# Expert loop of the MoE stage: scatter of each expert's result deferred into the next trip, with the up-projection bias moved to the end of its accumulation

A Trainium2 kernel in raw Bass, reviewed for correctness before it was run.

## The reference

~~~python
import jax, jax.numpy as jnp
from jax import lax
import numpy as np
D_MODEL = 1024
BATCH = 1
SEQ = 256
DEPTH = 1
N_HEADS_ATTN = 8
HEAD_DIM = 64
ROPE_DIM = HEAD_DIM // 4
ROPE_THETA = 500000.0
N_HEADS_IDX = 8
IDX_DIM = 64
TOPK_MAX = 256
Q_BLOCK = 128
N_POOL_GROUPS = 4
POOL_GROUP_DIM = 64
POOL_WINDOWS = (2, 4, 8, 16)
N_MEM = 256
N_HEADS_MEM = 4
N_BRANCHES = 3
N_EXPERTS = 32
TOP_K = 4
D_EXPERT = D_MODEL
SWIGLU_ALPHA = 1.702
SWIGLU_LIMIT = 7.0
MOE_BLOCK = 128
EPS = 1e-6
ATTN_W = N_HEADS_ATTN * HEAD_DIM
POOL_W = N_POOL_GROUPS * POOL_GROUP_DIM
MEM_W = N_HEADS_MEM * HEAD_DIM
IDXQ_W = N_HEADS_IDX * IDX_DIM
IN_SPLITS = (ATTN_W, ATTN_W, ATTN_W, IDXQ_W, IDX_DIM, N_HEADS_IDX, POOL_W, MEM_W)
IN_W = sum(IN_SPLITS)
kernel_name = "hybrid_dsa_pool_memory_moe_block"
def rmsnorm(x, g):
    xf = x.astype(jnp.float32)
    y = xf * lax.rsqrt(jnp.mean(xf * xf, axis=-1, keepdims=True) + EPS)
    return (y * g.astype(jnp.float32)).astype(x.dtype)
def partial_rope(x, pos):
    half = ROPE_DIM // 2
    inv = jnp.power(jnp.float32(ROPE_THETA), -jnp.arange(half, dtype=jnp.float32) / half)
    ang = pos.astype(jnp.float32)[:, None] * inv[None, :]
    cos = jnp.cos(ang)[None, :, None, :]
    sin = jnp.sin(ang)[None, :, None, :]
    xr = x[..., :ROPE_DIM].astype(jnp.float32)
    x1, x2 = xr[..., :half], xr[..., half:]
    rot = jnp.concatenate([x1 * cos - x2 * sin, x2 * cos + x1 * sin], axis=-1).astype(x.dtype)
    return jnp.concatenate([rot, x[..., ROPE_DIM:]], axis=-1)
def dsa_attention(q, k, v, iq, ik, iw):
    B, S = q.shape[0], q.shape[1]
    n_top = min(TOPK_MAX, S // 4)
    nb = S // Q_BLOCK
    key_pos = jnp.arange(S, dtype=jnp.int32)
    gather = jax.vmap(lambda a, i: a[i])
    ikf = ik.astype(jnp.float32)
    def to_blocks(a):
        return jnp.moveaxis(a.reshape((B, nb, Q_BLOCK) + a.shape[2:]), 1, 0)
    def block(args):
        qb, iqb, iwb, start = args
        q_pos = start + jnp.arange(Q_BLOCK, dtype=jnp.int32)
        causal = key_pos[None, :] <= q_pos[:, None]
        sc = jnp.einsum('bqhd,bsd->bqhs', iqb.astype(jnp.float32), ikf) * (IDX_DIM ** -0.5)
        sc = jnp.einsum('bqhs,bqh->bqs', jax.nn.relu(sc), iwb.astype(jnp.float32))
        sc = jnp.where(causal[None], sc, -jnp.inf)
        _, sel = lax.top_k(sc, n_top)
        k_sel = gather(k, sel)
        v_sel = gather(v, sel)
        logits = jnp.einsum('bqhd,bqkhd->bhqk', qb, k_sel).astype(jnp.float32) * (HEAD_DIM ** -0.5)
        valid = sel <= q_pos[None, :, None]
        logits = jnp.where(valid[:, None], logits, -jnp.inf)
        p = jax.nn.softmax(logits, axis=-1).astype(v.dtype)
        return jnp.einsum('bhqk,bqkhd->bqhd', p, v_sel)
    starts = jnp.arange(nb, dtype=jnp.int32) * Q_BLOCK
    out = lax.map(block, (to_blocks(q), to_blocks(iq), to_blocks(iw), starts))
    return jnp.moveaxis(out, 0, 1).reshape(B, S, -1)
def multiscale_pool(u, w_group, scale):
    B, S = u.shape[0], u.shape[1]
    ug = u.reshape(B, S, N_POOL_GROUPS, POOL_GROUP_DIM)
    cs = jnp.cumsum(ug.astype(jnp.float32), axis=1)
    cs = jnp.concatenate([jnp.zeros_like(cs[:, :1]), cs], axis=1)
    t = jnp.arange(S, dtype=jnp.int32)[:, None]
    win = jnp.array(POOL_WINDOWS, dtype=jnp.int32)[None, :]
    lo = jnp.maximum(t + 1 - win, 0)
    g_idx = jnp.arange(N_POOL_GROUPS, dtype=jnp.int32)[None, :]
    win_sum = cs[:, 1:] - cs[:, lo, g_idx]
    cnt = (t + 1 - lo).astype(jnp.float32)[None, :, :, None]
    pooled = (win_sum / cnt - ug.astype(jnp.float32)).astype(u.dtype)
    mixed = jnp.einsum('bsgc,gcd->bsgd', pooled, w_group)
    return mixed.reshape(B, S, POOL_W) * scale
def memory_attention(qm, mem_n, w_mem_kv):
    B, S = qm.shape[0], qm.shape[1]
    M = mem_n.shape[1]
    kv = mem_n @ w_mem_kv
    km = kv[..., :MEM_W].reshape(B, M, N_HEADS_MEM, HEAD_DIM)
    vm = kv[..., MEM_W:].reshape(B, M, N_HEADS_MEM, HEAD_DIM)
    q = qm.reshape(B, S, N_HEADS_MEM, HEAD_DIM)
    logits = jnp.einsum('bshd,bmhd->bhsm', q, km).astype(jnp.float32) * (HEAD_DIM ** -0.5)
    p = jax.nn.softmax(logits, axis=-1).astype(vm.dtype)
    return jnp.einsum('bhsm,bmhd->bshd', p, vm).reshape(B, S, MEM_W)
def moe(xn, w_router, b_router, w_up, b_up, w_down, b_down):
    B, S, D = xn.shape
    N = B * S
    A = N * TOP_K
    xt = xn.reshape(N, D)
    logits = (xt @ w_router + b_router).astype(jnp.float32)
    top_val, top_idx = lax.top_k(logits, TOP_K)
    gate = jax.nn.softmax(top_val, axis=-1)
    e_flat = top_idx.reshape(A).astype(jnp.int32)
    tok_flat = jnp.repeat(jnp.arange(N, dtype=jnp.int32), TOP_K)
    g_flat = gate.reshape(A)
    order = jnp.argsort(e_flat)
    e_sorted = e_flat[order]
    counts = jnp.bincount(e_flat, length=N_EXPERTS).astype(jnp.int32)
    padded = ((counts + MOE_BLOCK - 1) // MOE_BLOCK) * MOE_BLOCK
    start = jnp.cumsum(counts) - counts
    pend = jnp.cumsum(padded)
    pstart = pend - padded
    dest = pstart[e_sorted] + (jnp.arange(A, dtype=jnp.int32) - start[e_sorted])
    n_rows = A + N_EXPERTS * MOE_BLOCK
    n_blocks = n_rows // MOE_BLOCK
    row_tok = jnp.full((n_rows,), N, jnp.int32).at[dest].set(tok_flat[order])
    row_gate = jnp.zeros((n_rows,), jnp.float32).at[dest].set(g_flat[order])
    block_e = jnp.minimum(
        jnp.searchsorted(pend, jnp.arange(n_blocks, dtype=jnp.int32) * MOE_BLOCK, side='right'),
        N_EXPERTS - 1).astype(jnp.int32)
    x_pad = jnp.concatenate([xt, jnp.zeros((1, D), xt.dtype)], axis=0)
    def expert_block(args):
        rows, e = args
        hb = x_pad[rows] @ w_up[e] + b_up[e]
        glu = jnp.minimum(hb[:, :D_EXPERT], SWIGLU_LIMIT)
        lin = jnp.clip(hb[:, D_EXPERT:], -SWIGLU_LIMIT, SWIGLU_LIMIT)
        act = glu * jax.nn.sigmoid(SWIGLU_ALPHA * glu) * (lin + 1.0)
        return act @ w_down[e] + b_down[e]
    y_rows = lax.map(expert_block, (row_tok.reshape(n_blocks, MOE_BLOCK), block_e)).reshape(n_rows, D)
    y = jnp.zeros((N + 1, D), jnp.float32).at[row_tok].add(row_gate[:, None] * y_rows.astype(jnp.float32))
    return y[:N].reshape(B, S, D).astype(xn.dtype)
def setup_inputs(seed: int = 0) -> dict:
    key = jax.random.key(seed)
    ks = jax.random.split(key, 24)
    f32 = jnp.float32
    L = DEPTH
    def nrm(k, shape, fan_in):
        return jax.random.normal(k, shape, f32) * (fan_in ** -0.5)
    def gain(k, shape):
        return 1.0 + 0.05 * jax.random.normal(k, shape, f32)
    def bias(k, shape, s=0.02):
        return s * jax.random.normal(k, shape, f32)
    return {
        "x": jax.random.normal(ks[0], (BATCH, SEQ, D_MODEL), f32),
        "mem": jax.random.normal(ks[1], (BATCH, N_MEM, D_MODEL), f32),
        "norm_mix_g": gain(ks[2], (L, D_MODEL)),
        "w_in": nrm(ks[3], (L, D_MODEL, IN_W), D_MODEL),
        "w_gate": nrm(ks[4], (L, D_MODEL, N_BRANCHES * D_MODEL), D_MODEL),
        "b_gate": bias(ks[5], (L, N_BRANCHES * D_MODEL)),
        "w_proj_attn": nrm(ks[6], (L, ATTN_W, D_MODEL), ATTN_W),
        "w_proj_pool": nrm(ks[7], (L, POOL_W, D_MODEL), POOL_W),
        "w_proj_mem": nrm(ks[8], (L, MEM_W, D_MODEL), MEM_W),
        "pool_w_group": nrm(ks[9], (L, N_POOL_GROUPS, POOL_GROUP_DIM, POOL_GROUP_DIM), POOL_GROUP_DIM),
        "pool_scale": gain(ks[10], (L, POOL_W)),
        "mem_norm_g": gain(ks[11], (L, D_MODEL)),
        "w_mem_kv": nrm(ks[12], (L, D_MODEL, 2 * MEM_W), D_MODEL),
        "w_out": nrm(ks[13], (L, D_MODEL, D_MODEL), D_MODEL),
        "norm_ffn_g": gain(ks[14], (L, D_MODEL)),
        "w_router": nrm(ks[15], (L, D_MODEL, N_EXPERTS), D_MODEL),
        "b_router": bias(ks[16], (L, N_EXPERTS), 0.01),
        "w_up": nrm(ks[17], (L, N_EXPERTS, D_MODEL, 2 * D_EXPERT), D_MODEL),
        "b_up": bias(ks[18], (L, N_EXPERTS, 2 * D_EXPERT)),
        "w_down": nrm(ks[19], (L, N_EXPERTS, D_EXPERT, D_MODEL), D_EXPERT),
        "b_down": bias(ks[20], (L, N_EXPERTS, D_MODEL)),
        "norm_final_g": gain(ks[21], (D_MODEL,)),
    }
def reference(x, mem, norm_mix_g, w_in, w_gate, b_gate, w_proj_attn, w_proj_pool, w_proj_mem,
              pool_w_group, pool_scale, mem_norm_g, w_mem_kv, w_out, norm_ffn_g,
              w_router, b_router, w_up, b_up, w_down, b_down, norm_final_g):
    B, S, D = x.shape
    pos = jnp.arange(S, dtype=jnp.int32)
    split_points = tuple(int(p) for p in np.cumsum(IN_SPLITS)[:-1])
    h = x
    for l in range(DEPTH):
        xn = rmsnorm(h, norm_mix_g[l])
        proj = xn @ w_in[l]
        q, k, v, iq, ik, iw, u, qm = jnp.split(proj, split_points, axis=-1)
        q = partial_rope(q.reshape(B, S, N_HEADS_ATTN, HEAD_DIM), pos)
        k = partial_rope(k.reshape(B, S, N_HEADS_ATTN, HEAD_DIM), pos)
        v = v.reshape(B, S, N_HEADS_ATTN, HEAD_DIM)
        iq = partial_rope(iq.reshape(B, S, N_HEADS_IDX, IDX_DIM), pos)
        ik = partial_rope(ik.reshape(B, S, 1, IDX_DIM), pos)[:, :, 0]
        iw = iw * (N_HEADS_IDX ** -0.5)
        y_attn = dsa_attention(q, k, v, iq, ik, iw)
        y_pool = multiscale_pool(u, pool_w_group[l], pool_scale[l])
        y_mem = memory_attention(qm, rmsnorm(mem, mem_norm_g[l]), w_mem_kv[l])
        gates = jax.nn.sigmoid(xn @ w_gate[l] + b_gate[l]).reshape(B, S, N_BRANCHES, D)
        merged = (gates[:, :, 0] * (y_attn @ w_proj_attn[l])
                  + gates[:, :, 1] * (y_pool @ w_proj_pool[l])
                  + gates[:, :, 2] * (y_mem @ w_proj_mem[l]))
        h = h + merged @ w_out[l]
        h = h + moe(rmsnorm(h, norm_ffn_g[l]), w_router[l], b_router[l], w_up[l], b_up[l],
                    w_down[l], b_down[l])
    return rmsnorm(h, norm_final_g)
_drawn_inputs = setup_inputs
def setup_inputs(seed=0):
    import zlib
    import numpy as np
    out = dict(_drawn_inputs(seed))
    spreads = {}
    factors = {'b_gate': 3.714, 'mem_norm_g': 3.436, 'b_up': 5.587, 'b_down': 6.378}
    for name, (base, spread) in spreads.items():
        noise = np.random.default_rng([zlib.crc32(name.encode()), seed]).standard_normal(out[name].shape)
        drawn = base * np.exp(spread * noise) if base else spread * noise
        out[name] = __import__('jax').numpy.asarray(drawn.astype(out[name].dtype))
    for name, factor in factors.items():
        out[name] = (out[name] * factor).astype(out[name].dtype)
    return out
~~~

## The kernel before

This version passed the check below.

Parts that the change does not touch are left out, as marked.

~~~python
from contextlib import ExitStack
import concourse.bass as bass
from concourse import mybir
F32 = mybir.dt.float32
BF16 = mybir.dt.bfloat16
I32 = mybir.dt.int32
ALU = mybir.AluOpType
ACT = mybir.ActivationFunctionType
AX = mybir.AxisListType
P = 128
S = 256
B = S // P
D = 1024
KC = D // P
M = 256
HEADS = 8
IHEADS = 8
MHEADS = 4
HD = 64
ROPE = 16
HALF = ROPE // 2
TOPK = S // 4
G = 4
NE = 32
TOP = 4
FE = 1024
EPS = 1e-6
ALPHA = 1.702
LIMIT = 7.0
SLOTS = 64
MAX_ROUNDS = S // SLOTS
BIG = 3.0e38
TAKEN = -3.4e38
UNSEL = -1.0e30
C_Q, C_K, C_V, C_IQ, C_IK, C_IW, C_U, C_QM = 0, 512, 1024, 1536, 2048, 2112, 2120, 2376
IN_W = 2632
A_W = C_QM - C_IK
GB = 2 * KC + 2
N_CONST = 9
RING_SLOTS = 6
RS = 4096
FRONT = ["A", "IQ", "Q", "K", "V", "QM", "KV", "G0", "G1", "G2", "G3", "G4", "G5", "PA", "PPM", "O0", "O1"]
UP_W = 2 * FE
UP_CHUNKS = D // P
DOWN_W = 2 * D
DOWN_SLOTS = FE // P // 2
DOWN0 = UP_CHUNKS * UP_W
def psum_jobs():
    jobs = [("gains", "dve")]
# ... lines 50 to 75 left out
JOBS = psum_jobs()
FILLED = {name: n + 1 for n, (name, _) in enumerate(JOBS)}
BANK = {name: n % 8 for n, (name, _) in enumerate(JOBS)}
OWNER = dict(JOBS)
EMPTIED = {}
# ... lines 81 to 83 left out
LAST_USE = {b: FILLED[b, 1] for b in ("A", "IQ", "Q", "K", "V")}
# ... lines 85 to 88 left out
def hybrid_layer_kernel(nc, x, mem, w_in, w_gate, w_proj_attn, w_proj_pool, w_proj_mem, gains, pool_w_group,
# ... lines 90 to 92 left out
    with ctx:
        def sb(name, shape, dt=F32):
            return ctx.enter_context(nc.sbuf_tensor(name, shape, dt))
        def sem(name):
            return ctx.enter_context(nc.semaphore(name))
        ring = sb("ring", [P, RING_SLOTS * RS])
        h_s = sb("h_s", [P, B, D])
        xn_area = sb("xn_area", [P, B, D])
        mem_s = sb("mem_s", [P, B, D])
# ... lines 102 to 174 left out
        b_rest = view(mem_s, 0, UP_W)
        b_part = misc[:, :].bitcast(BF16)
        b_mid = view(p_s, 0, 1024).bitcast(BF16)
        b_down_s = view(qT, 0, D)
        gf_bc = view(kT, 0, D)
        g2_bc = view(v_s, 0, D)
        glu = view(gate_area, 0, FE // 2)
        lin = view(gate_area, 512, FE // 2)
        sig = view(gate_area, 1024, FE // 2)
        act_s = view(gate_area, 1536, FE // 2)
        xeT = view(gate_area, 4096, KC, SLOTS)
        actT = view(gate_area, 4608, KC // 2, P)
        sel_slot = view(gate_area, 5120, B, SLOTS)
        put = view(gate_area, 5248, B, P)
        putT = view(gate_area, 5504, B, P)
        hot = view(gate_area, 5760, SLOTS // 2).bitcast(BF16)
        y_s = view(pT_s, 0, D)
        fin = mem_s
        psum = ctx.enter_context(nc.psum_tensor("psum", [P, 8, 512], F32))
# ... lines 194 to 201 left out
        got_block = [sem(f"got_block{i}") for i in range(RING_SLOTS)]
        got_up = [sem(f"got_up{i}") for i in range(UP_CHUNKS)]
        got_down = [sem(f"got_down{i}") for i in range(DOWN_SLOTS)]
        bank_filled = sem("bank_filled")
# ... lines 206 to 209 left out
        got_eps = sem("got_eps")
        inverse = sem("inverse")
        lin_ready = sem("lin_ready")
        squares = sem("squares")
        scaled = sem("scaled")
        roped = sem("roped")
        relu_ready = sem("relu_ready")
        relu_used = sem("relu_used")
        bias_ready = sem("bias_ready")
        max_ready = sem("max_ready")
        exp_ready = sem("exp_ready")
        p_ready = sem("p_ready")
        merged_ready = sem("merged_ready")
        parts_ready = sem("parts_ready")
        route_max = sem("route_max")
        route_exp = sem("route_exp")
        selected = sem("selected")
        weighted = sem("weighted")
        g_final = sem("g_final")
        route_done = sem("route_done")
        dve_own = sem("dve_own")
        act_own = sem("act_own")
        pool_own = sem("pool_own")
        slots_ready = sem("slots_ready")
        put_ready = sem("put_ready")
        gathered = sem("gathered")
        xe_ready = sem("xe_ready")
        put_turned = sem("put_turned")
        putT_ready = sem("putT_ready")
        up_used = sem("up_used")
        down_used = sem("down_used")
        glu_ready = sem("glu_ready")
        sig_ready = sem("sig_ready")
        act_ready = sem("act_ready")
        act_turned = sem("act_turned")
        actT_ready = sem("actT_ready")
        y_ready = sem("y_ready")
        put_done = sem("put_done")
        added = sem("added")
        stored = sem("stored")
        block = ctx.enter_context(nc.Block())
        def ring_block(n, cols):
            s = (n % RING_SLOTS) * RS
            return ring[:, s:s + KC * cols].rearrange("p (k n) -> p k n", n=cols)
        def rows(w):
            return w.rearrange("(k p) n -> p k n", p=P)
        def block_arrived(eng, name):
            n = FRONT.index(name)
            eng.wait_ge(got_block[n % RING_SLOTS], 16 * (n // RING_SLOTS + 1))
            return n
        def bank(name):
            return psum[:, BANK[name], :]
        def rounds_of(eng):
            return nc.values_load(rounds_i[0:1, 0:1], engines=[eng.engine], min_val=1, max_val=MAX_ROUNDS)
        @block.sync
        def _(sp):
            sp.dma_start(h_s[:], x.rearrange("a (b p) d -> p (a b) d", p=P)).then_inc(got_x, 16)
            win = rows(w_in[0])
            wgt = rows(w_gate[0])
# ... lines 269 to 275 left out
            for n, name in enumerate(FRONT):
                if n >= RING_SLOTS:
                    sp.wait_ge(bank_filled, LAST_USE[FRONT[n - RING_SLOTS]])
                for ap, at in src[name]:
                    k, cols = ap.shape[1], ap.shape[2]
                    s = (n % RING_SLOTS) * RS + at
                    dst = ring[:, s:s + k * cols].rearrange("p (k n) -> p k n", n=cols)
                    sp.dma_start(dst, ap).then_inc(got_block[n % RING_SLOTS], 16)
            def load_up(e, k):
# ... lines 285 to 292 left out
            last = {n % RING_SLOTS: LAST_USE[name] for n, name in enumerate(FRONT)}
            for k in range(UP_CHUNKS):
                sp.wait_ge(bank_filled, last[k // 2])
                load_up(0, k)
# ... lines 297 to 299 left out
            def expert_weights(e, i):
                for k in range(UP_CHUNKS):
                    sp.wait_ge(up_used, (i - 1) * UP_CHUNKS + k + 1)
                    load_up(e, k)
                for j in range(DOWN_SLOTS):
# ... lines 305 to 308 left out
            sp.wait_ge(route_done, 1)
            rounds = rounds_of(sp)
            with sp.If(rounds > 1):
                with sp.Fori(1, rounds) as r:
                    with sp.Fori(0, NE) as e:
                        expert_weights(e, r * NE + e)
            sp.wait_ge(stored, 16 * B)
        @block.gpsimd
        def _(pool):
# ... lines 318 to 324 left out
            def rotate(t, b, heads, last):
# ... lines 326 to 333 left out
                own[0] += 1
                nc.gpsimd.tensor_tensor(v[:, :, 0:ROPE], c, s, ALU.add).then_inc(roped, 1)
                last[0] += 1
                pool.wait_ge(roped, last[0])
# ... lines 338 to 347 left out
            pool.wait_ge(bank_filled, FILLED["x2T", 3])
            link(nc.gpsimd.tensor_copy(b_part[0:96, :], b_up_s[0:96, :]))
            link(nc.gpsimd.tensor_tensor(b_rest[0:96, :], b_up_s[0:96, :], b_part[0:96, :], ALU.subtract))
            link(nc.gpsimd.tensor_copy(b_mid[0:96, :], b_rest[0:96, :]))
            link(nc.gpsimd.tensor_tensor(b_rest[0:96, :], b_rest[0:96, :], b_mid[0:96, :], ALU.subtract))
            nc.gpsimd.tensor_copy(b_part[32:64, :], b_mid[32:64, :])
            nc.gpsimd.tensor_copy(b_part[64:96, :], b_rest[64:96, :]).then_inc(parts_ready, 1)
        @block.scalar
        def _(act):
# ... lines 357 to 381 left out
            act.wait_ge(got_eps, 1)
            link(rms_stats(h_s, 0, got_x, 16))
            nc.scalar.activation(st[:, 4:6], st[:, 0:2], ACT.Sqrt, bias=eps_s[:, 0:1], scale=1.0 / D)\
              .then_inc(squares, 1)
# ... lines 386 to 473 left out
            act.dma_start(g2_bc, norm_ffn_g.to_broadcast([P, D])).then_inc(got_late, 16)
            link(rms_stats(h_s, 16, dve_emptied, EMPTIED["out", B - 1, 1]))
            nc.scalar.activation(st[:, 20:22], st[:, 16:18], ACT.Sqrt, bias=eps_s[:, 0:1], scale=1.0 / D)\
              .then_inc(squares, 1)
            for j in range(4):
                copy(("x2T", j), xT[:, 2 * j:2 * j + 2, :], pair)
            act.wait_ge(route_max, 1)
            for b in range(B):
                ins = nc.scalar.activation(gex[:, b, :], rt[:, b, TOP:], ACT.Exp, bias=rsm[:, b:b + 1])
            ins.then_inc(route_exp, 1)
            def take_gathered(i):
                act.wait_ge(gathered, i + 1)
                nc.scalar.activation(xeT, psum[:, 2, :].rearrange("p (k c) -> p k c", k=KC), ACT.Copy)\
                  .then_inc(xe_ready, 1)
            take_gathered(0)
            act.wait_ge(route_done, 1)
            rounds = rounds_of(act)
            with act.Fori(0, rounds) as r:
                with act.Fori(0, NE) as e:
                    i = r * NE + e
                    act.wait_ge(glu_ready, i + 1)
                    nc.scalar.activation(sig, glu, ACT.Sigmoid, scale=ALPHA).then_inc(sig_ready, 1)
                    take_gathered(i + 1)
                    act.wait_ge(put_turned, i + 1)
                    nc.scalar.activation(putT, psum[:, 3, 0:B * P].rearrange("p (b c) -> p b c", b=B), ACT.Copy)\
                      .then_inc(putT_ready, 1)
                    act.wait_ge(act_turned, i + 1)
                    nc.scalar.activation(actT, psum[:, 2, :].rearrange("p (q c) -> p q c", c=P), ACT.Copy)\
                      .then_inc(actT_ready, 1)
                    act.wait_ge(down_used, DOWN_SLOTS * (i + 1))
                    nc.scalar.activation(y_s, psum[:, 5:7, :].rearrange("p a n -> p (a n)"), ACT.Copy)\
                      .then_inc(y_ready, 1)
            act.wait_ge(added, 2 + 4 * NE * rounds)
            link(rms_stats(h_s, 24, None, None))
            nc.scalar.activation(st[:, 28:30], st[:, 24:26], ACT.Sqrt, bias=eps_s[:, 0:1], scale=1.0 / D)\
              .then_inc(squares, 1)
            for b in range(B):
                act.wait_ge(g_final, b + 1)
                act.dma_start(out[0, b * P:(b + 1) * P, :], fin[:, b, :]).then_inc(stored, 16)
        @block.vector
        def _(dve):
            own = [0]
            def link(ins):
                own[0] += 1
                ins.then_inc(dve_own, 1)
                dve.wait_ge(dve_own, own[0])
            nc.vector.memset(eps_s[:], EPS).then_inc(got_eps, 1)
            def scale_rows(dst, src, at, count, gain=None):
                dve.wait_ge(squares, count)
                nc.vector.reciprocal(st[:, at + 6:at + 8], st[:, at + 4:at + 6]).then_inc(inverse, 1)
                dve.wait_ge(inverse, count)
                for b in range(B):
                    if gain is None:
                        ins = nc.vector.tensor_scalar(dst[:, b, :], src[:, b, :], st[:, at + 6 + b:at + 7 + b],
                                                      None, ALU.mult)
                    else:
                        ins = nc.vector.scalar_tensor_tensor(out=dst[:, b, :], in0=src[:, b, :],
                                                             scalar=st[:, at + 6 + b:at + 7 + b], in1=gain,
                                                             op0=ALU.mult, op1=ALU.mult)
                    if count < 4:
                        ins.then_inc(scaled, 1)
                    else:
# ... lines 536 to 540 left out
            nc.vector.tensor_copy(gT[:, 0:gains.shape[0]], t[:, 0:gains.shape[0]]).then_inc(dve_emptied, 1)
            scale_rows(xn_area, h_s, 0, 1)
            scale_rows(mem_s, mem_s, 8, 2)
            for b in range(B):
# ... lines 545 to 559 left out
            for h in range(IHEADS):
                dve.wait_ge(act_emptied, EMPTIED["idx", h])
                for b in range(B):
                    cols = slice(b * P, P + b * S)
                    if h == 0:
                        ins = nc.vector.tensor_scalar(idx[:, cols], relu_s[:, h % 2, cols], iw_s[:, b, h:h + 1], None,
                                                      ALU.mult)
                    else:
                        ins = nc.vector.scalar_tensor_tensor(out=idx[:, cols], in0=relu_s[:, h % 2, cols],
                                                             scalar=iw_s[:, b, h:h + 1], in1=idx[:, cols],
                                                             op0=ALU.mult, op1=ALU.add)
                ins.then_inc(relu_used, 1)
                dve.wait_ge(relu_used, h + 1)
            dve.wait_ge(got_const, 16 * N_CONST)
            nc.vector.tensor_tensor(idx[:, 0:P], idx[:, 0:P], causal[:], ALU.add)
            link(nc.vector.tensor_tensor(idx[:, 2 * P:3 * P], idx[:, 2 * P:3 * P], causal[:], ALU.add))
            def take_top(b, first, n):
                cols = slice(b * P, P + b * S)
                for _ in range(first, first + n):
                    link(nc.vector.max(out=top8[:, b, :], in_=idx[:, cols]))
                    link(nc.vector.match_replace(out=idx[:, cols], in_to_replace=top8[:, b, :], in_values=idx[:, cols],
                                                 imm_value=TAKEN))
                if first + n == TOPK // 8:
                    link(nc.vector.tensor_scalar(bias[:, cols], idx[:, cols], (TAKEN - BIG) / 2, UNSEL, ALU.is_gt,
                                                 ALU.mult))
                    d = slice(2 * b * P, (2 * b + 1) * P)
                    link(nc.vector.tensor_tensor(bias[:, d], bias[:, d], causal[:], ALU.add))
            for j in range(2):
                t = empty(("pool", j))
# ... lines 589 to 595 left out
            def maxima(n):
# ... lines 597 to 601 left out
                else:
                    t = empty(("sc", n))
                    dve.wait_ge(exp_ready, n - 1)
                    for b in range(B):
                        cols = slice(b * P, P + b * S)
                        ins = nc.vector.tensor_tensor(lg_s[:, n % 2, cols], t[:, cols], bias[:, cols], ALU.add)
                    ins.then_inc(dve_emptied, 1)
                    dve.wait_ge(dve_emptied, EMPTIED["sc", n])
                    for b in range(B):
                        cols = slice(b * P, P + b * S)
                        ins = nc.vector.reduce_max(sm[:, n % 2, 4 + b:5 + b], lg_s[:, n % 2, cols], AX.X)
                    link(ins)
                nc.vector.tensor_scalar(sm[:, n % 2, 0:2], sm[:, n % 2, 4:6], -HD ** -0.5, None, ALU.mult)\
# ... lines 615 to 623 left out
            def take_o(n):
                t = empty(("o", n))
                lo = HD * (n % 2)
                dst = ymT[lo:lo + HD, n // 2, :] if n < MHEADS else yT_area[lo:lo + HD, (n - MHEADS) // 2, :]
                nc.vector.tensor_copy(dst, t[lo:lo + HD, 0:S]).then_inc(dve_emptied, 1)
            nh = MHEADS + HEADS
            maxima(0)
# ... lines 631 to 641 left out
            for f in range(KC):
                for i in range(3):
                    t = empty(("br", f, i))
                    ins = nc.vector.scalar_tensor_tensor(out=mix_t[:, i, :], in0=gates[:, KC * i + f, :], scalar=1.0,
                                                         in1=t[:, 0:S], op0=ALU.add, op1=ALU.mult)
                    ins.then_inc(dve_emptied, 1)
                dve.wait_ge(dve_emptied, EMPTIED["br", f, 2])
                link(nc.vector.tensor_tensor(mix_t[:, 0, :], mix_t[:, 0, :], mix_t[:, 1, :], ALU.add))
                nc.vector.tensor_tensor(merged[:, f, :], mix_t[:, 0, :], mix_t[:, 2, :], ALU.add)\
                  .then_inc(merged_ready, 1)
                dve.wait_ge(merged_ready, f + 1)
            for b in range(B):
                for hf in range(2):
                    t = empty(("out", b, hf))
                    cols = slice(hf * 512, hf * 512 + 512)
                    nc.vector.scalar_tensor_tensor(out=h_s[:, b, cols], in0=t, scalar=0.5, in1=h_s[:, b, cols],
                                                   op0=ALU.mult, op1=ALU.add).then_inc(dve_emptied, 1)
            dve.wait_ge(got_late, 48)
            scale_rows(xn2, h_s, 16, 3, g2_bc)
            nc.vector.memset(rt[:, :, 0:TOP], BIG)
            nc.vector.tensor_copy(expert_b[:], expert_f[:])
            t = empty("logits")
            nc.vector.tensor_tensor(rt[:, :, TOP:], t[:, 0:B * NE].rearrange("p (b e) -> p b e", b=B), br_s[:],
                                    ALU.add).then_inc(dve_emptied, 1)
            dve.wait_ge(dve_emptied, EMPTIED["logits"])
            for b in range(B):
# ... lines 668 to 686 left out
            t = empty("pos")
            pos = t[:, 0:B * NE].rearrange("p (b e) -> p b e", b=B)
            nc.vector.scalar_tensor_tensor(out=posm[:, :, 0:NE], in0=pos, scalar=1.0, in1=sel[:], op0=ALU.add,
                                           op1=ALU.mult)
            nc.vector.tensor_scalar(rt8[:, 0, 0:MAX_ROUNDS], iota[:, 0:MAX_ROUNDS], float(SLOTS), None, ALU.mult)
            nc.vector.reduce_max(rsm[:, 6:7], t[:, B * NE:(B + 1) * NE], AX.X).then_inc(dve_emptied, 1)
            dve.wait_ge(dve_emptied, EMPTIED["pos"])
            link(nc.vector.tensor_scalar(posm[:, :, 0:NE], posm[:, :, 0:NE], -1.0, None, ALU.add))
            nc.vector.tensor_scalar(posm[:, :, NE:NE + 1], posm[:, :, 0:1], -float(SLOTS), None, ALU.add)
            link(nc.vector.tensor_scalar(rt8[:, 1, 0:MAX_ROUNDS], rt8[:, 0, 0:MAX_ROUNDS], rsm[:, 6:7], None,
                                         ALU.is_lt))
            link(nc.vector.reduce_sum(rsm[:, 7:8], rt8[:, 1, 0:MAX_ROUNDS], AX.X))
            nc.vector.tensor_copy(rounds_i[:, :], rsm[0:1, 7:8]).then_inc(route_done, 1)
            def gather_columns(e, n):
                if n is not None:
                    dve.wait_ge(gathered, n)
                for b in range(B):
                    ins = nc.vector.tensor_scalar(sel_slot[:, b, :], iota[:, 0:SLOTS], posm[:, b, bass.ds(e, 1)], None,
                                                  ALU.is_equal)
                ins.then_inc(slots_ready, 1)
            gather_columns(0, None)
            t = empty("gateT")
            nc.vector.tensor_copy(gateT_s[:], t[0:NE, 0:S]).then_inc(dve_emptied, 1)
            for b in range(B):
                for hf in range(2):
                    t = empty(("bdown", b, hf))
                    cols = slice(hf * 512, hf * 512 + 512)
                    nc.vector.tensor_tensor(h_s[:, b, cols], t, h_s[:, b, cols], ALU.add).then_inc(dve_emptied, 1)
            nc.vector.engine_nop().then_inc(added, 2)
            dve.wait_ge(route_done, 1)
            rounds = rounds_of(dve)
            link_base = own[0]
            with dve.Fori(0, rounds) as r:
                with dve.Fori(0, NE) as e:
                    i = r * NE + e
                    gather_columns(e + 1, i + 1)
                    for b in range(B):
                        nc.vector.tensor_scalar(put[:, b, :], iota[:], posm[:, b, bass.ds(e, 1)],
                                                gts[:, b, bass.ds(e, 1)], ALU.is_equal, ALU.mult)
                    nc.vector.tensor_copy(hot[0:96, :], expert_b[:, bass.ds(e, 1)].to_broadcast([96, SLOTS]))\
                      .then_inc(put_ready, 1)
                    dve.wait_ge(up_used, UP_CHUNKS * (i + 1))
                    nc.vector.tensor_scalar(glu, psum[:, 0, :], LIMIT, None, ALU.min).then_inc(glu_ready, 1)
                    nc.vector.tensor_scalar(lin, psum[:, 1, :], LIMIT, -LIMIT, ALU.min, ALU.max).then_inc(lin_ready, 1)
                    dve.wait_ge(lin_ready, 2 * i + 1)
                    nc.vector.scalar_tensor_tensor(out=lin, in0=lin, scalar=1.0, in1=glu, op0=ALU.add, op1=ALU.mult)\
                      .then_inc(lin_ready, 1)
                    dve.wait_ge(sig_ready, i + 1)
                    dve.wait_ge(lin_ready, 2 * i + 2)
                    nc.vector.tensor_tensor(act_s, lin, sig, ALU.mult).then_inc(act_ready, 1)
                    for j in range(4):
                        b, hf = j // 2, j % 2
                        cols = slice(hf * 512, hf * 512 + 512)
                        dve.wait_ge(put_done, 4 * i + j + 1)
                        nc.vector.tensor_tensor(h_s[:, b, cols], psum[:, 4 + 3 * (j % 2), :], h_s[:, b, cols],
                                                ALU.add).then_inc(added, 1)
                nc.vector.tensor_scalar(posm[:], posm[:], -float(SLOTS), None, ALU.add).then_inc(dve_own, 1)
                dve.wait_ge(dve_own, link_base + r + 1)
            scale_rows(fin, h_s, 24, 4, gf_bc)
        @block.tensor
        def _(pe):
            def fill(name):
                n = FILLED[name] - 1
                if n >= 8:
                    prev, who = JOBS[n - 8]
                    pe.wait_ge(emptied[who], EMPTIED[prev])
                return bank(name)
            def done(ins):
                ins.then_inc(bank_filled, 1)
            pe.wait_ge(got_ident, 16)
            pe.wait_ge(got_gains, 16)
            t = fill("gains")
            n = gains.shape[0]
            done(nc.tensor.transpose(t[:, 0:n], graw[0:n, :], ident[0:n, 0:n]))
            def transposes(kind, src, count_sem, count):
                for j in range(4):
                    t = fill((kind, j))
                    for c in range(2):
                        k = 2 * j + c
                        for b in range(B):
                            if j == 0 and c == 0 and count_sem is not None:
                                pe.wait_ge(count_sem, count + b)
                            ins = nc.tensor.transpose(t[:, c * S + b * P:c * S + (b + 1) * P],
                                                      src[:, b, k * P:(k + 1) * P], ident[:])
                    done(ins)
            transposes("xT", xn_area, scaled, 1)
            def project(name, cols, lhsT, jobs):
                n = block_arrived(pe, name)
                w = ring_block(n, cols)
                for b in range(B):
                    t = fill((jobs, b))
                    for k in range(KC):
                        ins = nc.tensor.matmul(t[:, 0:cols], lhsT[:, k, b * P:(b + 1) * P], w[:, k, :], start=(k == 0),
                                               stop=(k == KC - 1))
                    done(ins)
# ... lines 782 to 798 left out
            pe.wait_ge(act_emptied, EMPTIED["ikT"])
            def causal_scores(t, qt, kt, lo, c):
                nc.tensor.matmul(t[:, 0:P], qt[lo:lo + HD, c, 0:P], kt[lo:lo + HD, 0:P], start=True, stop=True)
                return nc.tensor.matmul(t[:, P:P + S], qt[lo:lo + HD, c, P:S], kt[lo:lo + HD, 0:S], start=True,
                                        stop=True)
            for h in range(IHEADS):
                t = fill(("idx", h))
# ... lines 806 to 837 left out
            for g in range(G):
                lo = HD * (g % 2)
                ins = nc.tensor.matmul(t[lo:lo + HD, (g // 2) * S:(g // 2 + 1) * S], wg_s[:, g, :],
                                       pooledT[0:HD, g, :], start=True, stop=True)
            done(ins)
            for name, src_t, r in (("qT", q_s, 6), ("kT", k_s, 8)):
# ... lines 844 to 851 left out
            def scores(n):
                t = fill(("sc", n))
                if n < MHEADS:
                    lo = HD * (n % 2)
                    for b in range(B):
                        ins = nc.tensor.matmul(t[:, b * M:(b + 1) * M], qmT[lo:lo + HD, n // 2, b * P:(b + 1) * P],
                                               kmT[lo:lo + HD, n // 2, :], start=True, stop=True)
                    done(ins)
                else:
# ... lines 861 to 873 left out
            def attend(n):
                t = fill(("o", n))
                pe.wait_ge(act_emptied, EMPTIED["pT", n])
                lo = HD * (n % 2)
                v = vm_s[:, :, n * HD:(n + 1) * HD] if n < MHEADS else v_s[:, :, (n - MHEADS) * HD:(n - MHEADS + 1) * HD]
                nc.tensor.matmul(t[lo:lo + HD, 0:S], v[:, 0, :], pT_s[:, n % 2, 0:S], start=True, stop=False)
                if n < MHEADS:
                    ins = nc.tensor.matmul(t[lo:lo + HD, 0:S], v[:, 1, :], pT_s[:, n % 2, S:2 * S], start=False,
                                           stop=True)
                else:
                    ins = nc.tensor.matmul(t[lo:lo + HD, P:S], v[:, 1, :], pT_s[:, n % 2, S:S + P], start=False,
                                           stop=True)
                done(ins)
            def gate(m):
# ... lines 888 to 909 left out
            for f in range(KC):
                fc = slice(f * P, (f + 1) * P)
                for i, (w, y, ks) in enumerate(((wa, yT_area, range(4)), (wpm, yT_area, range(2)), (wpm, ymT, range(2)))):
                    t = fill(("br", f, i))
# ... lines 914 to 920 left out
            for b in range(B):
                for hf in range(2):
                    t = fill(("out", b, hf))
                    w = ring_block(n1 if hf else n0, 512)
                    for k in range(KC):
                        pe.wait_ge(merged_ready, k + 1)
# ... lines 927 to 934 left out
                    ins = nc.tensor.matmul(t[:, b * NE:(b + 1) * NE], xT[:, k, b * P:(b + 1) * P], wr_s[:, k, :],
                                           start=(k == 0), stop=(k == KC - 1))
            done(ins)
            t = fill("pos")
            pe.wait_ge(selected, 1)
            pe.wait_ge(ones_set, 1)
            nc.tensor.matmul(t[:, 0:NE], before[:], sel[:, 0, :], start=True, stop=True)
            nc.tensor.matmul(t[:, NE:2 * NE], ones[:], sel[:, 0, :], start=True, stop=False)
            nc.tensor.matmul(t[:, NE:2 * NE], before[:], sel[:, 1, :], start=False, stop=True)
            nc.tensor.matmul(t[:, 2 * NE:3 * NE], ones[:], sel[:, 0, :], start=True, stop=False)
            done(nc.tensor.matmul(t[:, 2 * NE:3 * NE], ones[:], sel[:, 1, :], start=False, stop=True))
            t = fill("gateT")
            pe.wait_ge(weighted, 1)
            for b in range(B):
                ins = nc.tensor.transpose(t[0:NE, b * P:(b + 1) * P], gts[:, b, :], ident[:])
            done(ins)
            pe.wait_ge(dve_emptied, EMPTIED["gateT"])
            for b in range(B):
                for hf in range(2):
                    t = fill(("bdown", b, hf))
                    done(nc.tensor.matmul(t, gateT_s[:, b * P:(b + 1) * P], b_down_s[0:NE, hf * 512:hf * 512 + 512],
                                          start=True, stop=True))
            def gather(n):
                pe.wait_ge(slots_ready, n + 1)
                for k in range(KC):
                    for b in range(B):
                        ins = nc.tensor.matmul(psum[:, 2, k * SLOTS:(k + 1) * SLOTS], xn2[:, b, k * P:(k + 1) * P],
                                               sel_slot[:, b, :], start=(b == 0), stop=(b == B - 1))
                ins.then_inc(gathered, 1)
            pe.wait_ge(dve_emptied, EMPTIED["bdown", B - 1, 1])
            gather(0)
            pe.wait_ge(parts_ready, 1)
            pe.wait_ge(route_done, 1)
            rounds = rounds_of(pe)
            with pe.Fori(0, rounds) as r:
                with pe.Fori(0, NE) as e:
                    i = r * NE + e
                    pe.wait_ge(xe_ready, i + 1)
                    pe.wait_ge(put_ready, i + 1)
                    tiles = ((0, 0), (SLOTS, 512))
                    for c in range(2):
                        for lo, col in tiles:
                            nc.tensor.matmul(psum[lo:lo + SLOTS, c, :], hot[0:96, :],
                                             b_part[0:96, col + FE * c:col + FE * c + 512], start=True, stop=False)
                    for k in range(UP_CHUNKS):
                        pe.wait_ge(got_up[k], 16 * (i + 1))
                        for c in range(2):
                            for lo, col in tiles:
                                at = k * UP_W + col + FE * c
                                ins = nc.tensor.matmul(psum[lo:lo + SLOTS, c, :], xeT[:, k, :], ring[:, at:at + 512],
                                                       start=False, stop=(k == UP_CHUNKS - 1))
                        ins.then_inc(up_used, 1)
                    gather(i + 1)
                    for b in range(B):
                        ins = nc.tensor.transpose(psum[:, 3, b * P:(b + 1) * P], put[:, b, :], ident[:])
                    ins.then_inc(put_turned, 1)
                    pe.wait_ge(xe_ready, i + 2)
                    pe.wait_ge(act_ready, i + 1)
                    for q in range(KC // 2):
                        ins = nc.tensor.transpose(psum[:, 2, q * P:(q + 1) * P], act_s[:, q * P:(q + 1) * P], ident[:])
                    ins.then_inc(act_turned, 1)
                    pe.wait_ge(actT_ready, i + 1)
                    for j in range(DOWN_SLOTS):
                        pe.wait_ge(got_down[j], 16 * (i + 1))
                        for c in range(2):
                            for t_ in range(2):
                                at = DOWN0 + j * DOWN_W + t_ * D + 512 * c
                                f = 2 * j + t_
                                lhsT = actT[:, f % 4, (f // 4) * SLOTS:(f // 4 + 1) * SLOTS]
                                ins = nc.tensor.matmul(psum[t_ * SLOTS:(t_ + 1) * SLOTS, 5 + c, :], lhsT,
                                                       ring[:, at:at + 512], start=(j == 0), stop=(j == DOWN_SLOTS - 1))
                        ins.then_inc(down_used, 1)
                    pe.wait_ge(y_ready, i + 1)
                    pe.wait_ge(putT_ready, i + 1)
                    for j in range(4):
                        b, hf = j // 2, j % 2
                        pe.wait_ge(added, 4 * i + j + 1)
                        nc.tensor.matmul(psum[:, 4 + 3 * (j % 2), :], putT[:, b, :], y_s[:, hf * 512:hf * 512 + 512],
                                         start=True, stop=True).then_inc(put_done, 1)
def shape_constants():
    import numpy as np
    f = np.float32
    iota = np.tile(np.arange(SLOTS, dtype=f), (P, P // SLOTS))
    before = np.triu(np.ones((P, P), f), 1)
    causal = np.where(np.arange(P)[None, :] <= np.arange(P)[:, None], f(0), f(-BIG)).astype(f)
    inv = np.power(f(500000.0), -np.arange(HALF, dtype=f) / f(HALF)).astype(f)
    ang = np.arange(S, dtype=f)[:, None] * inv[None, :]
    cos, sin = np.cos(ang).astype(f), np.sin(ang).astype(f)
    rope = np.concatenate([cos, cos, -sin, sin], axis=1)
    t = np.arange(S)
    pool = np.zeros((S, G, S), f)
    for g, w in enumerate((2, 4, 8, 16)):
        lo = np.maximum(t + 1 - w, 0)
        inside = (t[:, None] >= lo[None, :]) & (t[:, None] <= t[None, :])
        pool[:, g, :] = inside / (t + 1 - lo)[None, :] - (t[:, None] == t[None, :])
    expert = np.tile(np.eye(NE, dtype=f), (3, 1))
    return {"ident": np.eye(P, dtype=f), "iota": iota, "before": before, "causal": causal, "rope": rope,
            "pool": pool, "expert": expert}
_INS = ["x", "mem", "w_in", "w_gate", "w_proj_attn", "w_proj_pool", "w_proj_mem", "gains", "pool_w_group", "w_mem_kv",
        "w_out", "norm_ffn_g", "w_router", "b_router", "w_up", "b_up", "w_down", "b_down", "norm_final_g",
        "c_ident", "c_iota", "c_before", "c_causal", "c_rope", "c_pool", "c_expert"]
def kernel(**inputs):
    import numpy as np
    import concourse.bacc as bacc
    from concourse.bass_utils import run_bass_kernel_spmd
    nc = bacc.Bacc("TRN2", target_bir_lowering=False, num_devices=1)
    data = {k: np.ascontiguousarray(v) for k, v in inputs.items()}
    data["gains"] = np.concatenate([data[k].reshape(-1, P) for k in
# ... lines 1043 to 1047 left out
    for name in _INS:
        a = data[name]
        arrays[f"in_{name}"] = a
        args.append(nc.dram_tensor(f"in_{name}", a.shape, mybir.dt.from_np(a.dtype), kind="ExternalInput").ap())
    args.append(nc.dram_tensor("out_0", (1, S, D), F32, kind="ExternalOutput").ap())
# ... lines 1053 to 1056 left out
~~~

## The change

The scatter matmuls that put an expert's rows back into the tokens are deferred by one trip and issued after two up-projection chunks of the next expert, so TensorE no longer sits waiting for `y_s` at the end of each trip. `take_back` on VectorE and `put_back` on TensorE form the pair. Zeroed `putT` and `y_s` feed the first trip, and one extra call after the loops drains the last expert. The bias matmul moves behind the up chunks with its own semaphore `up_done`, so `hot` and `put` are needed later.

~~~diff
--- before.py
+++ after.py
@@ -235,8 +235,9 @@
         gathered = sem("gathered")
         xe_ready = sem("xe_ready")
         put_turned = sem("put_turned")
         putT_ready = sem("putT_ready")
+        up_done = sem("up_done")
         up_used = sem("up_used")
         down_used = sem("down_used")
         glu_ready = sem("glu_ready")
         sig_ready = sem("sig_ready")
@@ -502,9 +503,9 @@
                       .then_inc(actT_ready, 1)
                     act.wait_ge(down_used, DOWN_SLOTS * (i + 1))
                     nc.scalar.activation(y_s, psum[:, 5:7, :].rearrange("p a n -> p (a n)"), ACT.Copy)\
                       .then_inc(y_ready, 1)
-            act.wait_ge(added, 2 + 4 * NE * rounds)
+            act.wait_ge(added, 2 + 4 * (NE * rounds + 1))
             link(rms_stats(h_s, 24, None, None))
             nc.scalar.activation(st[:, 28:30], st[:, 24:26], ACT.Sqrt, bias=eps_s[:, 0:1], scale=1.0 / D)\
               .then_inc(squares, 1)
             for b in range(B):
@@ -712,8 +713,17 @@
                     t = empty(("bdown", b, hf))
                     cols = slice(hf * 512, hf * 512 + 512)
                     nc.vector.tensor_tensor(h_s[:, b, cols], t, h_s[:, b, cols], ALU.add).then_inc(dve_emptied, 1)
             nc.vector.engine_nop().then_inc(added, 2)
+            def take_back(n):
+                for j in range(4):
+                    b, hf = j // 2, j % 2
+                    cols = slice(hf * 512, hf * 512 + 512)
+                    dve.wait_ge(put_done, 4 * n + j + 1)
+                    nc.vector.tensor_tensor(h_s[:, b, cols], psum[:, 4 + 3 * (j % 2), :], h_s[:, b, cols],
+                                            ALU.add).then_inc(added, 1)
+            nc.vector.memset(putT, 0.0).then_inc(putT_ready, 1)
+            nc.vector.memset(y_s, 0.0).then_inc(y_ready, 1)
             dve.wait_ge(route_done, 1)
             rounds = rounds_of(dve)
             link_base = own[0]
             with dve.Fori(0, rounds) as r:
@@ -724,25 +734,21 @@
                         nc.vector.tensor_scalar(put[:, b, :], iota[:], posm[:, b, bass.ds(e, 1)],
                                                 gts[:, b, bass.ds(e, 1)], ALU.is_equal, ALU.mult)
                     nc.vector.tensor_copy(hot[0:96, :], expert_b[:, bass.ds(e, 1)].to_broadcast([96, SLOTS]))\
                       .then_inc(put_ready, 1)
-                    dve.wait_ge(up_used, UP_CHUNKS * (i + 1))
+                    take_back(i)
+                    dve.wait_ge(up_done, i + 1)
                     nc.vector.tensor_scalar(glu, psum[:, 0, :], LIMIT, None, ALU.min).then_inc(glu_ready, 1)
                     nc.vector.tensor_scalar(lin, psum[:, 1, :], LIMIT, -LIMIT, ALU.min, ALU.max).then_inc(lin_ready, 1)
                     dve.wait_ge(lin_ready, 2 * i + 1)
                     nc.vector.scalar_tensor_tensor(out=lin, in0=lin, scalar=1.0, in1=glu, op0=ALU.add, op1=ALU.mult)\
                       .then_inc(lin_ready, 1)
                     dve.wait_ge(sig_ready, i + 1)
                     dve.wait_ge(lin_ready, 2 * i + 2)
                     nc.vector.tensor_tensor(act_s, lin, sig, ALU.mult).then_inc(act_ready, 1)
-                    for j in range(4):
-                        b, hf = j // 2, j % 2
-                        cols = slice(hf * 512, hf * 512 + 512)
-                        dve.wait_ge(put_done, 4 * i + j + 1)
-                        nc.vector.tensor_tensor(h_s[:, b, cols], psum[:, 4 + 3 * (j % 2), :], h_s[:, b, cols],
-                                                ALU.add).then_inc(added, 1)
                 nc.vector.tensor_scalar(posm[:], posm[:], -float(SLOTS), None, ALU.add).then_inc(dve_own, 1)
                 dve.wait_ge(dve_own, link_base + r + 1)
+            take_back(NE * rounds)
             scale_rows(fin, h_s, 24, 4, gf_bc)
         @block.tensor
         def _(pe):
             def fill(name):
@@ -960,8 +966,16 @@
                     for b in range(B):
                         ins = nc.tensor.matmul(psum[:, 2, k * SLOTS:(k + 1) * SLOTS], xn2[:, b, k * P:(k + 1) * P],
                                                sel_slot[:, b, :], start=(b == 0), stop=(b == B - 1))
                 ins.then_inc(gathered, 1)
+            def put_back(n):
+                pe.wait_ge(y_ready, n + 1)
+                pe.wait_ge(putT_ready, n + 1)
+                for j in range(4):
+                    b, hf = j // 2, j % 2
+                    pe.wait_ge(added, 4 * n + j + 1)
+                    nc.tensor.matmul(psum[:, 4 + 3 * (j % 2), :], putT[:, b, :], y_s[:, hf * 512:hf * 512 + 512],
+                                     start=True, stop=True).then_inc(put_done, 1)
             pe.wait_ge(dve_emptied, EMPTIED["bdown", B - 1, 1])
             gather(0)
             pe.wait_ge(parts_ready, 1)
             pe.wait_ge(route_done, 1)
@@ -969,22 +983,25 @@
             with pe.Fori(0, rounds) as r:
                 with pe.Fori(0, NE) as e:
                     i = r * NE + e
                     pe.wait_ge(xe_ready, i + 1)
-                    pe.wait_ge(put_ready, i + 1)
                     tiles = ((0, 0), (SLOTS, 512))
-                    for c in range(2):
-                        for lo, col in tiles:
-                            nc.tensor.matmul(psum[lo:lo + SLOTS, c, :], hot[0:96, :],
-                                             b_part[0:96, col + FE * c:col + FE * c + 512], start=True, stop=False)
                     for k in range(UP_CHUNKS):
+                        if k == 2:
+                            put_back(i)
                         pe.wait_ge(got_up[k], 16 * (i + 1))
                         for c in range(2):
                             for lo, col in tiles:
                                 at = k * UP_W + col + FE * c
                                 ins = nc.tensor.matmul(psum[lo:lo + SLOTS, c, :], xeT[:, k, :], ring[:, at:at + 512],
-                                                       start=False, stop=(k == UP_CHUNKS - 1))
+                                                       start=(k == 0), stop=False)
                         ins.then_inc(up_used, 1)
+                    pe.wait_ge(put_ready, i + 1)
+                    for c in range(2):
+                        for lo, col in tiles:
+                            ins = nc.tensor.matmul(psum[lo:lo + SLOTS, c, :], hot[0:96, :],
+                                                   b_part[0:96, col + FE * c:col + FE * c + 512], start=False, stop=True)
+                    ins.then_inc(up_done, 1)
                     gather(i + 1)
                     for b in range(B):
                         ins = nc.tensor.transpose(psum[:, 3, b * P:(b + 1) * P], put[:, b, :], ident[:])
                     ins.then_inc(put_turned, 1)
@@ -1003,15 +1020,9 @@
                                 lhsT = actT[:, f % 4, (f // 4) * SLOTS:(f // 4 + 1) * SLOTS]
                                 ins = nc.tensor.matmul(psum[t_ * SLOTS:(t_ + 1) * SLOTS, 5 + c, :], lhsT,
                                                        ring[:, at:at + 512], start=(j == 0), stop=(j == DOWN_SLOTS - 1))
                         ins.then_inc(down_used, 1)
-                    pe.wait_ge(y_ready, i + 1)
-                    pe.wait_ge(putT_ready, i + 1)
-                    for j in range(4):
-                        b, hf = j // 2, j % 2
-                        pe.wait_ge(added, 4 * i + j + 1)
-                        nc.tensor.matmul(psum[:, 4 + 3 * (j % 2), :], putT[:, b, :], y_s[:, hf * 512:hf * 512 + 512],
-                                         start=True, stop=True).then_inc(put_done, 1)
+            put_back(NE * rounds)
 def shape_constants():
     import numpy as np
     f = np.float32
     iota = np.tile(np.arange(SLOTS, dtype=f), (P, P // SLOTS))
~~~

## The check

The check is the build for the chip, then a run in the instruction-level simulator with its race detector on. The run must end, and the outputs must be finite and agree with the reference within bounds. The ways it can end:

A. it passes
B. a data race: two accesses to the same memory (SBUF, PSUM or DRAM) that nothing orders, a PSUM bank conflict among them
C. a semaphore race: a wait that different increments can meet, or an increment or clear that is not ordered with a wait and can change what the wait sees
D. deadlock or hang: instructions wait on each other for ever, whether the build finds the cycle, the simulator stops, or the run times out
E. NaN or inf turns up in an output or on the way
F. wrong values: finite, but they differ from the reference by more than the check allows
G. a read of memory that was never written or still holds another tile's data, or an access out of bounds
H. the build refuses the kernel: no space, an operand or instruction that the hardware rules do not allow, or a check of the builder such as low-precision accumulation
I. the chip stops the program with an error

## The review, before the run

The main risk is ordering that the old trip end supplied. VectorE used to finish every trip on `dve.wait_ge(put_done, 4 * i + j + 1)`. TensorE raised that count after every other read of the trip, so each buffer VectorE rewrote at the top of the next trip was free. That wait now concerns the previous expert and stands after the `put` and `hot` writes, so each such buffer needs a fresh proof.

**`put` (least trusted).**
- VectorE writes it at the top of trip i, right after `gather_columns(e + 1, i + 1)`, which waits for `gathered >= i + 1`.
- TensorE reads it in `nc.tensor.transpose(psum[:, 3, b * P:(b + 1) * P], put[:, b, :], ident[:])`.
- In TensorE's trip i-1 the order is bias, `up_done`, `gather(i)` (which raises `gathered` to i+1), then the transposes of `put`. The wait therefore passes before those transposes.
- Concretely, take i = 1. VectorE has seen `put_done` 4, `up_done` 1, `sig_ready` 1 and `gathered` 2. All four are raised before TensorE's trip-0 transposes, or do not depend on them.
- The ScalarE path does not help. `sig_ready` 1 comes from a Sigmoid that precedes `act.wait_ge(put_turned, i + 1)` in the same trip.
- VectorE never waits on `put_turned`, and `take_back(1)` comes only after the writes. Expert 1's `put` can overwrite expert 0's while TensorE still reads it.
- `put_ready` orders only the opposite direction, write before read.
- The distance is short: two 64-column `sel_slot` writes against two 128-column transposes. The Trainium skill's architecture overview says engines run in parallel and synchronize only through semaphores.

**`hot`.** The bias matmuls read it before `up_done`, and VectorE waits for `up_done` i in trip i-1. Safe.

**`sel_slot`.** The wait on `gathered` covers it. Safe.

**`act_s`, `glu`, `sig`.** `take_back(i)` precedes their rewrite. It waits on `put_back(i)`, which TensorE issues after the trip i-1 act transposes and after `act_ready`. Safe.

**`putT`, `y_s`.** ScalarE rewrites them after `put_turned` i+1 and `down_used` 4(i+1), both raised after `put_back(i)`. The two memsets follow the `bdown` evacuations on VectorE, so the earlier users of `pT_s` and `gate_area` have finished. Nothing unwritten is read.

**`y_ready`, `putT_ready`.** VectorE adds one to each, and ScalarE adds one per trip. ScalarE's first increment needs TensorE past `put_back(0)`, so only the memsets can meet the wait for 1. Safe.

**`added`.**
- It starts at 2. `put_back(n)` waits for 4n+1 to 4n+4, and `take_back(n-1)` leaves 4n+2.
- For j=2 and j=3, `take_back(n)` supplies the count.
- The final value is 2+4(32·rounds+1), which matches ScalarE's wait. Safe.

**PSUM.**
- Banks 4 and 7 are guarded by `added`.
- Banks 0 and 1 are rewritten after `act_ready`.
- Bank 2 is guarded by `xe_ready` and `actT_ready`.
- Bank 3 and banks 5–6 are covered by the `putT_ready` and `y_ready` waits in `put_back(i)`.
- Each up group starts at k=0 and ends on the bias. The interleaved scatter uses other banks, so no partial sum loses its written-bits.

**Ring.** `up_used` still counts eight per trip, so the weight loads are unaffected.

**Hang.** In trip 0 the first two scatter matmuls pass on the initial 2, and VectorE reaches `take_back(0)` without needing anything later from TensorE. The last `put_back(NE * rounds)` needs `y_ready` 32·rounds+1, which is exactly what is produced.

**Numerics.** Moving the bias changes only the fp32 summation order. The extra scatter adds zeros.

Every other ordering closes. The write of `put` against the previous trip's transposes does not, and a race detector that follows semaphores should report it at the second expert.

Chances: A 6%, B 87%, C 2%, D 1%, E 0.5%, F 2%, G 0.5%, H 0.5%, I 0.5%.

Forecast: B.

## The result

The version failed with a data race.

~~~text
RaceCondition: Single-core race (core 0)
WRITE(gate_area) without proper synchronization with prior op READ(gate_area) which is PE instruction #707, but this WRITE is only synchronized with PE instructions through #706.
Prior Instruction I-2354 :  PE Matmult out=[dt.float32@psum_set+1536:[[4096, 128], [1, 128]]] in=[dt.float32@ident_set:[[128, 128], [1, 128]], dt.float32@gate_area_set+5248:[[6144, 128], [1, 128]]] start_tensor_calc=True stop_tensor_calc=True is_transpose=True tile_size=(128, 128) tile_position=(0, 0) 
Current Instruction I-1267 : DVE TensorScalarPtr out=[dt.float32@gate_area_set+5248:[[6144, 128], [1, 128]]] in=[dt.float32@iota_set:[[128, 128], [1, 128]], dt.float32@posm_set:R[DVE_tmp_1270][[66, 128], [1, 1]], dt.float32@gts_set:R[DVE_tmp_1272][[64, 128], [1, 1]]] op0=AluOpType.is_equal reverse0=False op1=AluOpType.mult reverse1=False apply_transpose=False is_tensor_scalar_addr=False is_scalar_tensor_tensor=False is_tensor_tensor_scan=False negate_second_output=False 
~~~

## The repair

A later version passed the same check. Against the failing version:

~~~diff
--- before.py
+++ after.py
@@ -724,24 +724,24 @@
             nc.vector.memset(putT, 0.0).then_inc(putT_ready, 1)
             nc.vector.memset(y_s, 0.0).then_inc(y_ready, 1)
             dve.wait_ge(route_done, 1)
             rounds = rounds_of(dve)
             link_base = own[0]
             with dve.Fori(0, rounds) as r:
                 with dve.Fori(0, NE) as e:
                     i = r * NE + e
                     gather_columns(e + 1, i + 1)
+                    take_back(i)
                     for b in range(B):
                         nc.vector.tensor_scalar(put[:, b, :], iota[:], posm[:, b, bass.ds(e, 1)],
                                                 gts[:, b, bass.ds(e, 1)], ALU.is_equal, ALU.mult)
                     nc.vector.tensor_copy(hot[0:96, :], expert_b[:, bass.ds(e, 1)].to_broadcast([96, SLOTS]))\
                       .then_inc(put_ready, 1)
-                    take_back(i)
                     dve.wait_ge(up_done, i + 1)
                     nc.vector.tensor_scalar(glu, psum[:, 0, :], LIMIT, None, ALU.min).then_inc(glu_ready, 1)
                     nc.vector.tensor_scalar(lin, psum[:, 1, :], LIMIT, -LIMIT, ALU.min, ALU.max).then_inc(lin_ready, 1)
                     dve.wait_ge(lin_ready, 2 * i + 1)
                     nc.vector.scalar_tensor_tensor(out=lin, in0=lin, scalar=1.0, in1=glu, op0=ALU.add, op1=ALU.mult)\
                       .then_inc(lin_ready, 1)
                     dve.wait_ge(sig_ready, i + 1)
                     dve.wait_ge(lin_ready, 2 * i + 2)
                     nc.vector.tensor_tensor(act_s, lin, sig, ALU.mult).then_inc(act_ready, 1)
~~~

## Which parts matter

Each of these was run through the same check:

- only the part of the repair at lines 733 to 733 (from `for b in range(B):`) of the failing version: failed with a data race ("RaceCondition: Single-core race (core 0) / READ(h_s) without proper synchronization with prior op WRITE(h_s) which is DVE instruction #262, but this READ is only synchronized with DVE instructions through #261. / Prior Instruction I-1280 : DVE TensorTensor wait:S[put_done]>=R[DVE_tmp_1277] out=[dt.float32@h_s_set+1024:[[2048, 128], [1, 512]]] in=[dt.float32@psum_set+2048:[[4096, 128], [1, 512]], dt.float32@h_s_set+1024:[[2048, 128], [1, 512]]] op=AluOpType.add  update:S[added]++1")
- only the part of the repair at lines 738 to 738 (from `take_back(i)`) of the failing version: deadlocked ("DeadlockException: Deadlock detected! / simulate(): machine quiescent with 12 timeline(s) still parked — deadlock: /   core 0 I-1293: parked on SemWait { wait: SyncWait { sync_type: semaphore, id: 159, ant_name: Some("up_done"), wait_mode: sem_ge_reg, wait_value: None, wait_reg: Some("DVE_tmp_1250") }, receive_overhead_ns: 7 }")

## Why

**The fault.** VectorE rewrites `put` at the top of each trip, with `nc.vector.tensor_scalar(put[:, b, :], ...)`. TensorE reads the previous contents in `nc.tensor.transpose(psum[:, 3, b * P:(b + 1) * P], put[:, b, :], ident[:])`. After the change, nothing orders that read before that write.

The old code had this order. VectorE ended trip i-1 waiting for `put_done`, and TensorE raised those counts after that trip's transposes. The change puts `take_back(i)` after the writes of `put` and `hot`, so those waits no longer stand in front of the write.

The nearest wait left is in `gather_columns(e + 1, i + 1)`, for `gathered >= i + 1`. In TensorE's trip i-1, `gather(i)` raises `gathered` to i+1 on its last matmul. The transposes of `put` follow it. For i = 1, the wait for `gathered >= 2` can therefore pass with both trip-0 transposes still outstanding. `put_done` 4, `up_done` 1 and `sig_ready` 1 do not depend on those transposes either.

**The message.** The write lands at `gate_area_set+5248`, which is `put` (`view(gate_area, 5248, B, P)`) with b = 0. The prior read is a transpose of the same 128 columns into `psum_set+1536`, which is bank 3 at 512 words per bank. The write is ordered with TensorE "only ... through #706", and the read is #707. In the code the instruction just before the first transpose is the last gather matmul, so #706 fits the `gathered` wait. The message names no trip; trip 1 is the earliest that can race.

**The repair.** It moves `take_back(i)` between `gather_columns` and the writes of `put`. That call waits for `put_done` 4i+1 to 4i+4. TensorE raises these in `put_back(i)`, in trip i, behind the trip i-1 transposes. `put_back(i)` also waits for `putT_ready` i+1. ScalarE raises that in its trip i-1 after `act.wait_ge(put_turned, i + 1)`, which there waits for a count of i and needs those transposes complete. The write now truly follows the read, so this is a cure and does not merely silence the check.

The move does not hang, because this change also put `pe.wait_ge(put_ready, i + 1)` behind the up chunks. TensorE reaches `put_back(i)` at k == 2 without needing the new `put`.

**The two halves.** The two changed lines are one move, and neither works alone.

- **Insertion alone.** `take_back(i)` runs twice per trip. The second call finds its waits already met, so for j = 2 and j = 3 nothing orders its read of `h_s` after the first call's write. The reported write is at `h_s_set+1024` from bank 4, which is j = 2. The j = 3 wait for `put_done` 4n+4 implies `added` 4n+4, which needs only j = 0 and j = 1. This fits #261 ordered and #262 not. The same pattern exists in trip 0, before `put` can race, so this run does not show whether the first race was gone. The full repair's pass shows that.
- **Removal alone.** The only `take_back` left stands after the loops. In trip 0, TensorE's `put_back(0)` stands before its `up_done` increment. VectorE's `dve.wait_ge(up_done, i + 1)` stands before that remaining `take_back`. `added` is 2, so the j = 2 scatter waits for 3 from VectorE, while VectorE waits for `up_done` 1 from TensorE. The tool shows the `up_done` waiter; the `added` wait follows from the count.

The bias move, `up_done`, the memsets, the final drain and the new `added` total stay unchanged in the passing version. None of them is the fault.

A wait for `put_turned >= i` before the `put` writes would also name the reader directly. Not run. What it or the repair costs in time is not shown.

## On a chip

It could do harm: if VectorE reaches the write first, TensorE transposes the next expert's `put`, and `y_s` is added to the wrong tokens with the wrong gates, with finite values. This rests on the code and on the architecture overview of the Trainium skill, by which engines run in parallel and meet only through semaphores. Whether the timing would ever lose is not shown.

## The review in hindsight

The review chose B and named the exact pair the tool reported: VectorE's write of `put` against the previous trip's transposes.

The deciding step was placing the increment among TensorE's instructions: "`gather(i)` (which raises `gathered` to i+1), then the transposes of `put`. The wait therefore passes before those transposes." It then put numbers to i = 1 and showed that none of VectorE's other waits reached past those transposes. It also separated directions: "`put_ready` orders only the opposite direction, write before read."

Opening with the wait that used to end each trip, and asking for a fresh proof for every buffer it had covered, led straight to `put` while clearing `hot`, `sel_slot` and `act_s`. The passing repair keeps the waits that the review cited for those buffers, which agrees with its findings on them. For `hot` it also puts `take_back(i)` in front of the write, so the pass does not test that finding by itself. The phrase "at the second expert" is the earliest possible trip by its count; the message itself names none.

## What to carry to other kernels

When a wait at the end of a trip is deferred by one trip, list every buffer it freed by accident, and find for each a new wait that stands before the next write. For each candidate wait, place the increment in the other engine's program order: one raised just before the last read proves nothing about that read. When a call that waits and increments is moved, check both ends as one change, since here the insertion alone raced and the removal alone deadlocked.
